# A change to a kernel

A Trainium2 kernel in raw Bass. Each change is traced through the code before it is run; then its result is given, and at the end why.

## The inputs

From the reference program:

~~~python
D_MODEL = 1024
BATCH = 1
SEQ = 512
DEPTH = 2
DEC_BATCH = 8
DEC_SEQ = 4
PAST_LEN = 4096
PAGE_SIZE = 128
CHUNK = 128
A_HEADS = 4
D_A = D_MODEL // 2
A_HEAD_DIM = D_A // A_HEADS
POOL_WINDOWS = (2, 4, 8, 16)
B_GROUPS = len(POOL_WINDOWS)
D_B = D_MODEL // 2
B_GROUP_DIM = D_B // B_GROUPS
POOL_HIST = max(POOL_WINDOWS) - 1
D_C = D_MODEL // 2
CONV_C = 31
D_D = D_MODEL // 2
CONV_D = 3
N_MEM = 256
MEM_HEADS = 4
MEM_HEAD_DIM = D_MODEL // MEM_HEADS
N_GROUPS = 4
EXPERTS_PER_GROUP = 4
N_EXPERTS = N_GROUPS * EXPERTS_PER_GROUP
TOP_K_INNER = 2
D_EXPERT = 512
DN_ALPHA = (2 * DEPTH) ** 0.25
DN_BETA = (8 * DEPTH) ** -0.25
N_EVEN = (DEPTH + 1) // 2
N_ODD = DEPTH // 2
LN_EPS = 1e-5
kernel_name = 'hybrid_gmlp_pool_conformer_shortconv_hmoe_step'
~~~

The reference program's inputs, by name, type and shape:

~~~text
x_prompt: float32 [1, 512, 1024]
x_sample: float32 [8, 4, 1024]
cache_mem_k: float32 [2, 8, 256, 4, 256]
cache_mem_v: float32 [2, 8, 256, 4, 256]
state_pool: float32 [1, 8, 15, 512]
state_conv_c: float32 [1, 8, 30, 512]
state_conv_d: float32 [1, 8, 2, 512]
mem_prompt: float32 [1, 256, 1024]
w_in_ab: float32 [1, 1024, 1536]
ln_v_g: float32 [1, 512]
ln_v_b: float32 [1, 512]
w_spatial: float32 [1, 4, 128, 128]
b_spatial: float32 [1, 4, 128]
w_pool: float32 [1, 4, 128, 128]
pool_scale: float32 [1, 512]
w_out_ab: float32 [1, 1024, 1024]
w_in_cd: float32 [1, 1024, 2560]
conv_c_w: float32 [1, 31, 512]
conv_c_b: float32 [1, 512]
ln_c_g: float32 [1, 512]
ln_c_b: float32 [1, 512]
conv_d_w: float32 [1, 3, 512]
w_out_cd: float32 [1, 1024, 1024]
w_q: float32 [2, 1024, 1024]
w_k: float32 [2, 1024, 1024]
w_v: float32 [2, 1024, 1024]
w_o: float32 [2, 1024, 1024]
w_group: float32 [2, 1024, 4]
b_group: float32 [2, 4]
w_router: float32 [2, 1024, 16]
b_router: float32 [2, 16]
w_gate: float32 [2, 16, 1024, 512]
w_up: float32 [2, 16, 1024, 512]
w_down: float32 [2, 16, 512, 1024]
ln_g: float32 [2, 3, 1024]
ln_b: float32 [2, 3, 1024]
~~~

## The kernel

This version passes the check below. Parts that the changes do not touch are left out, as marked.

~~~python
from contextlib import ExitStack
import concourse.bass as bass
from concourse import mybir
ALU = mybir.AluOpType
ACT = mybir.ActivationFunctionType
AX = mybir.AxisListType.X
F32 = mybir.dt.float32
F32R = mybir.dt.float32r
BF16 = mybir.dt.bfloat16
U32 = mybir.dt.uint32
I32 = mybir.dt.int32
P = 128
def trunk_kernel(nc, a, outs):
    D = a["x_prompt"].shape[2]
    SEQ = a["x_prompt"].shape[1]
    NB, TS = a["x_sample"].shape[0], a["x_sample"].shape[1]
# ... lines 17 to 19 left out
    EXPERTS, FF = a["w_gate"].shape[1], a["w_gate"].shape[3]
    GROUPS = a["w_group"].shape[2]
    PER = EXPERTS // GROUPS
    HIST = a["state_pool"].shape[2]
    HALF = D // 2
    TAPS_C, TAPS_D = a["conv_c_w"].shape[1], a["conv_d_w"].shape[1]
    HC, HDD = TAPS_C - 1, TAPS_D - 1
    KC = D // P
    G4 = HALF // P
    NS = NB * TS
    TOK = SEQ + NS
    TILES = SEQ // P + 1
    LASTT = TILES - 1
# ... lines 33 to 35 left out
    ALPHA = (2 * DEPTH) ** 0.25
    EPS = 1e-5
    QSCALE = HD ** -0.5
    SLOTS = P
    LEVELS = -(-TOK // SLOTS) - 1
    FURTHER = 2 * TOK // SLOTS
    RING = 4
# ... lines 43 to 63 left out
        kind = "spl" if dst_split else "plain"
# ... lines 65 to 127 left out
    def share(semaphore, stages):
        at = 0
# ... lines 130 to 157 left out
    with ExitStack() as ctx:
        def sb(name, shape, dt=F32):
            return ctx.enter_context(nc.sbuf_tensor(name, shape, dt))
        SIGS = {}
        def sig(name):
            name = SHARED.get(name, (name, 0))[0]
            if name not in SIGS:
                SIGS[name] = ctx.enter_context(nc.semaphore("s_" + name))
            return SIGS[name]
        def past(name):
            return SHARED.get(name, (name, 0))[1]
# ... lines 169 to 171 left out
        h = sb("h", [P, TILES, D])
        xhi = sb("xhi", [P, KC, TOK], F32R)
        xlo = sb("xlo", [P, KC, TOK], F32R)
        gb = sb("gb", [P, 2, D])
        ARENA = 11008
        arena = sb("arena", [P, ARENA])
        ident = sb("ident", [P, P])
# ... lines 179 to 189 stand in the diff
        pool_scale = sb("pool_scale", [P, G4])
        CROWS = TAPS_C + TAPS_D + 3
# ... lines 192 to 205 left out
        rt = sb("rt", [P, 8, TILES])
        rw = sb("rw", [P, TILES, 2])
        member = sb("member", [P, TILES, EXPERTS], BF16)
        rank = sb("rank", [P, TILES, EXPERTS])
# ... lines 210 to 221 stand in the diff
        mem_rows = area(0, 2048, "p (m n) -> p m n", m=MT)
        kv_rows = [area(4074 + 1024 * i, 1024) for i in range(2)]
        memT = area(2048, 2048, "p (k n) -> p k n", k=KC)
        kv2_rows = [area(4352 + 1024 * i, 1024) for i in range(2)]
        ZW, SW = HIST + SEQ, HIST + TS
        ZL = ZW + NB * SW
# ... lines 228 to 238 left out
        CW, CSW = HC + SEQ, HC + TS
        CL = CW + NB * CSW
# ... lines 241 to 245 left out
        DW, DSW = HDD + SEQ, HDD + TS
        DL = DW + NB * DSW
# ... lines 248 to 257 left out
        KT = [area(4352 + 2048 * i, 2048, "p (k m) -> p k m", k=KC) for i in range(2)]
# ... lines 259 to 262 left out
        xg = [area(1024 * i, 1024) for i in range(2)]
        silu = area(2048, 512)
        hid = area(2560, 512)
        both = area(5760, 2 * TILES * EXPERTS, "p (j t e) -> p j t e", j=2, t=TILES)
        ye = [area(3072 + 1024 * i, 1024) for i in range(2)]
        hit = [area(5120 + 320 * i, 320).bitcast(BF16).rearrange("p (t n) -> p t n", t=TILES) for i in range(2)]
        logitT = area(6400, 640, p=ROUTE)
        back = [[area(6400 + 2048 * i + 1024 * j, 1024) for j in range(2)] for i in range(2)]
        wr_rows = area(10496, KC * ROUTE, "p (k n) -> p k n", k=KC)
        xgT_hi = xhi[:, :, 0:P]
        xgT_lo = xlo[:, :, 0:P]
# ... lines 274 to 280 stand in the diff
        first_rank = area(10784, FURTHER)
# ... lines 282 to 284 left out
        own = area(10800, TILES * EXPERTS, "p (t e) -> p t e", t=TILES)
# ... lines 286 to 291 stand in the diff
        hidT = area(1024, 512, "p (k n) -> p k n", k=4)
# ... lines 293 to 296 left out
        A_, B_, C_, D_ = range(4)
# ... lines 298 to 300 left out
        def by_head(rows_of):
# ... lines 302 to 307 stand in the diff
            return pair_flat(i).rearrange("p (k n) -> p k n", k=KC)
        block = ctx.enter_context(nc.Block())
        def wait_release(eng, i, shift=0):
            if i >= RING:
                kind, value = ring_release[i - RING]
                eng.wait_ge(sig("lo_made" if kind == "spl" else "plain_used"), value + shift)
        def chained(eng, name):
            n = [0]
            def link(ins):
                n[0] += 1
                ins.then_inc(sig(name), 1)
                eng.wait_ge(sig(name), n[0])
            def mark(ins):
                n[0] += 1
                ins.then_inc(sig(name), 1)
                return n[0]
# ... lines 324 to 351 left out
        def again(l, name):
            return sig(f"again{l}_{name}")
# ... lines 354 to 356 left out
        def _(sp):
            sp.dma_start(mem_rows, a["mem_prompt"][0].rearrange("(m p) n -> p m n", p=P)).then_inc(sig("mem_landed"), 16)
            i_raw = 0
            for u in UNITS:
                if u[0] == "unit":
                    _, key, src, wait_kv = u
                    if wait_kv:
                        if key[1]:
                            sp.wait_ge(sig("tails_stored"), 16 * (1 + NB + 2 * MT))
                        else:
                            for par in range(2):
                                sp.wait_ge(sig(f"kv_stored{par}"), 16 * MT)
                    wait_release(sp, i_raw)
                    for dst, part in src(raw[i_raw % RING][:, :]):
                        sp.dma_start(dst, part).then_inc(sig(f"raw_landed{i_raw % RING}"), 16)
                    i_raw += 1
                    if key == ("wk0", 3):
                        sp.dma_start(h[:, 0:LASTT, :], a["x_prompt"][0].rearrange("(t p) n -> p t n", p=P)).then_inc(sig("x_landed"), 16)
# ... lines 375 to 382 stand in the diff
                    slot = (rb + k) % RING
                    if isinstance(e, int):
                        src = w[e]
                    else:
                        src = w[bass.ds(e, 1)].rearrange("a p k n -> (a p) k n")
                    sp.dma_start(raw[slot][:, :].rearrange("p (k n) -> p k n", k=src.shape[1]), src).then_inc(sig(f"raw_landed{slot}"), 16)
# ... lines 389 to 432 left out
        def _(pe):
# ... lines 434 to 458 left out
            def column_product(tag, name, u, o, pair):
# ... lines 460 to 463 left out
                for k in range(KC):
                    at = k * 256 + o * P
# ... lines 466 to 471 left out
            def half_columns(tag, name, half):
# ... lines 473 to 476 left out
                for o in range(2):
                    for k in range(KC):
                        at = k * 256 + o * P
# ... lines 480 to 495 left out
            def product_then_columns(tag, name, operands_ready, first_half, after_tile=None):
                for t in range(TILES + 1):
# ... lines 498 to 504 left out
                    if t == TILES:
                        pe.wait_ge(sig(tag + "_res"), past(tag + "_res") + TILES)
                        pe.wait_ge(sig(tag + "_hi"), past(tag + "_hi") + 3)
                        pe.wait_ge(sig(tag + "_lo"), past(tag + "_lo") + 3)
# ... lines 509 to 512 left out
            def small_operands():
                pe.wait_ge(sig("small_landed0"), 16 * N_SMALL[0])
                for g in range(G4):
                    mm = pe.transpose(ps[:, 4, g * P:(g + 1) * P], ws_rows[:, g, :], ident[:, :])
                mm.then_inc(sig("ws_tr"), 1)
# ... lines 518 to 524 stand in the diff
            pe.wait_ge(sig("mem_lo"), past("mem_lo") + MT)
            n = 0
# ... lines 527 to 741 left out
            def router(l):
# ... lines 743 to 749 left out
                pe.transpose(ps[0:1, 7, 0:1], ident[0:1, 0:1], ident[0:1, 0:1]).then_inc(again(l, "used"), 1)
                pe.wait_ge(sig(f"member{l}"), past(f"member{l}") + 1)
                for t in range(TILES + 1):
                    for tt in range(min(t + 1, TILES)):
                        mm = pe.matmul(ps[:, 3, t * EXPERTS:(t + 1) * EXPERTS], (before if tt == t else ones)[:, :], member[:, tt, :],
                                       start=(tt == 0), stop=(tt == min(t, LASTT)))
                mm.then_inc(sig(f"rank{l}_mm"), 1)
            def experts(l):
                sb_ = MOE_SPL[l]
                def find_tokens(c, i):
                    n = c + 2 * i
                    pe.wait_ge(sig(f"hit{l}"), past(f"hit{l}") + n + 1)
# ... lines 762 to 768 stand in the diff
                    pe.wait_ge(sig(f"gathered{c % 2}"), 16 * (l * EXPERTS // 2 + c // 2 + 1) + 16 * i)
# ... lines 770 to 776 stand in the diff
                        s = (sb_ + k0 + q) % RING
                        pe.wait_ge(sig("hi_made"), unit_value(sb_, k0 + q, i))
                        pe.wait_ge(sig("lo_made"), unit_value(sb_, k0 + q, i))
                        for kk in range(k_unit):
                            k = q * k_unit + kk
                            for n, (x, w) in enumerate(((hi, whi), (lo, whi), (hi, wlo))):
                                for half in range(nbanks):
                                    at = (kk * nbanks + half) * 512
# ... lines 785 to 787 left out
                def step(c, i):
                    n, k = c + 2 * i, first_unit(c)
                    if c < EXPERTS:
                        pe.wait_ge(sig(f"xg{l}_hi"), past(f"xg{l}_hi") + n + 1)
                        pe.wait_ge(sig(f"xg{l}_lo"), past(f"xg{l}_lo") + n + 1)
                        if c:
                            pe.wait_ge(sig(f"hid{l}"), past(f"hid{l}") + n)
                        expert_product(k, i, 0, xgT_hi, xgT_lo, 4, 1)
                        expert_product(k + 2, i, 1, xgT_hi, xgT_lo, 4, 1)
# ... lines 797 to 802 stand in the diff
                        if c > 1:
                            pe.wait_ge(sig(f"ye{l}"), past(f"ye{l}") + n - 1)
                        expert_product(k, i, 2, hidT_hi, hidT_lo, 2, 2)
                    if c < EXPERTS:
                        pe.wait_ge(sig(f"hid{l}"), past(f"hid{l}") + n + 1)
                        if c:
                            pe.wait_ge(sig(f"hid{l}_lo"), past(f"hid{l}_lo") + n)
# ... lines 810 to 817 stand in the diff
                gathered_columns(0, 0)
# ... lines 819 to 827 left out
            def further(l):
                pe.wait_ge(sig(f"ye{l}"), past(f"ye{l}") + EXPERTS)
                pe.wait_ge(sig(f"hid{l}_lo"), past(f"hid{l}_lo") + EXPERTS)
                pe.wait_ge(sig(f"tok{l}"), past(f"tok{l}") + EXPERTS)
                n = further_blocks(pe, l)
# ... lines 833 to 839 stand in the diff
                    mm.then_inc(again(l, "tr"), 1)
# ... lines 841 to 847 stand in the diff
                    for part in range(2):
                        for q in range(2):
                            pe.wait_ge(again(l, f"landed{q}"), 32 + 48 * i)
                            for kk in range(4):
                                mm = pe.matmul(ps[:, part, :], rowsT[:, 4 * q + kk, :], again_slot(l, 2 * part + q)[:, 512 * kk:512 * kk + 512],
                                               start=(q == 0 and kk == 0), stop=(q == 1 and kk == 3))
                            mm.then_inc(again(l, "used"), 1)
                    pe.wait_ge(again(l, "hid"), 1 + i)
# ... lines 856 to 859 left out
                    for q in range(2):
                        pe.wait_ge(again(l, f"landed{q}"), 48 + 48 * i)
                        for kk in range(2):
                            for half in range(2):
                                at = 1024 * kk + 512 * half
# ... lines 865 to 1002 left out
        def _(act):
# ... lines 1004 to 1150 left out
            def make_hi_moe(l, k, i):
                r, s = MOE_RAW[l] + k, MOE_SPL[l] + k
                act.wait_ge(sig(f"raw_landed{r % RING}"), LANDED[r] + 48 * i)
                act.wait_ge(sig("split_used"), s - RING + 1 + 12 * i)
                act.activation(whi[s % RING][:, :], raw[r % RING][:, :], ACT.Copy).then_inc(sig("hi_made"), 1)
# ... lines 1156 to 1168 left out
            def experts(l):
                def gathered_hi(c, i):
                    n = c + 2 * i
                    act.wait_ge(sig(f"xg{l}_tr"), past(f"xg{l}_tr") + n + 1)
                    act.activation(xgT_hi, pair_chunks(C_), ACT.Copy).then_inc(sig(f"xg{l}_hi"), 1)
                def step(c, i):
                    n, k = c + 2 * i, first_unit(c)
                    if c < EXPERTS:
                        own, nxt = ahead(c)
                        for kk in own:
                            make_hi_moe(l, kk, i)
                        act.wait_ge(sig("split_used"), unit_value(MOE_SPL[l], k + 1, i))
# ... lines 1181 to 1191 stand in the diff
                        par = (c - 1) % 2
                        act.wait_ge(sig("split_used"), unit_value(MOE_SPL[l], down, i))
                        if c > 2:
                            act.wait_ge(sig(f"y{par}_stored"), 16 * (l * EXPERTS // 2 + (c - 1) // 2) + 16 * i)
                        elif l:
                            act.wait_ge(sig(f"y{par}_stored"), 16 * l * EXPERTS // 2)
                        act.activation(ye[par], pair_flat(B_), ACT.Copy).then_inc(sig(f"ye{l}"), 1)
# ... lines 1199 to 1209 stand in the diff
                    step(c, 0)
                with act.Fori(0, EXPERTS // 2 - 3) as i:
# ... lines 1212 to 1216 left out
            def further(l):
                act.wait_ge(sig(f"hid{l}"), past(f"hid{l}") + EXPERTS)
# ... lines 1219 to 1230 left out
            def conv_small():
# ... lines 1232 to 1237 left out
                at = 0
# ... lines 1239 to 1326 left out
        def _(dve):
# ... lines 1328 to 1337 left out
            def statistics(tag, t, m, pieces):
                for n, piece in enumerate(pieces):
                    ins = dve.bn_stats(bn[0:m, n, :], piece)
# ... lines 1341 to 1357 left out
            for g in range(G4):
                ins = dve.tensor_copy(zT[:, g, ZW:ZL].rearrange("p (b s) -> p b s", b=NB)[:, :, 0:HIST],
# ... lines 1360 to 1368 left out
            def pool_group(g):
# ... lines 1370 to 1379 left out
                dve.scalar_tensor_tensor(pz[:, g, SEQ:TOK].rearrange("p (b s) -> p b s", b=NB), s_s, 1.0 / w, z_s, ALU.mult, ALU.subtract)
                link(dve.tensor_tensor(pz[:, g, 0:w - 1], cur[:, HIST:HIST + w - 1], inv_count[:, 0:w - 1], ALU.mult))
                dve.tensor_tensor(pz[:, g, 0:w - 1], pz[:, g, 0:w - 1], zT[:, g, HIST:HIST + w - 1], ALU.subtract).then_inc(sig("pooled"), 1)
            def pooled_lo():
                for g in range(G4):
                    bank = 2 * ((g + 1) % 2)
                    dve.wait_ge(sig("b_hi"), g + 1)
                    dve.scalar_tensor_tensor(xlo[:, G4 + g, 0:SEQ], ps[:, bank, :], pool_scale[:, g:g + 1],
# ... lines 1388 to 1394 stand in the diff
                    m = rows(t)
# ... lines 1396 to 1407 left out
                if t >= 1:
# ... lines 1409 to 1412 left out
                    for g in range(G4):
                        u = uv[tt % 2][0:m, g * P:(g + 1) * P]
                        ins = dve.scalar_tensor_tensor(u, ps[0:m, 4 + tt % 2, g * P:(g + 1) * P], bias[0:m, g:g + 1], u, ALU.add, ALU.mult)
# ... lines 1416 to 1424 left out
            def residual_norm(tag, t, psum_ready):
# ... lines 1426 to 1428 left out
                ins = dve.scalar_tensor_tensor(hv, hv, ALPHA, pair_flat((t + odd(tag)) % 2)[0:m, :], ALU.mult, ALU.add)
# ... lines 1430 to 1444 left out
            def key_copy(l, n):
                key = ("k", l) if n == 0 else ("ks", l, n - 1)
                dst = KT[n % 2]
# ... lines 1448 to 1513 left out
            def router(l):
# ... lines 1515 to 1538 left out
                for j in range(2):
                    ins = dve.tensor_tensor(both[:, j, :, :].rearrange("p t (g k) -> p t g k", g=GROUPS),
# ... lines 1541 to 1543 left out
                dve.tensor_tensor(rt[:, 4, :], rt[:, 3, :], rt[:, 2, :], ALU.subtract).then_inc(sig(f"expert{l}_shift"), 1)
                dve.wait_ge(sig(f"rank{l}_mm"), past(f"rank{l}_mm") + 1)
# ... lines 1546 to 1548 left out
                dve.tensor_scalar(rank[:, :, :], rank[:, :, :], -1.0, None, ALU.add).then_inc(sig(f"ranked{l}"), 1)
            def weights_and_slots(l):
                dve.wait_ge(sig(f"group{l}_exp"), past(f"group{l}_exp") + 1)
                dve.wait_ge(sig(f"expert{l}_exp"), past(f"expert{l}_exp") + 1)
                link(dve.tensor_reduce(rt[:, 1, :], group_exp, AX, ALU.add))
                dve.reciprocal(rt[:, 1, :], rt[:, 1, :])
                link(dve.tensor_scalar(rt[:, 6, :], rt[:, 5, :], 1.0, None, ALU.add))
                link(dve.reciprocal(rt[:, 6, :], rt[:, 6, :]))
                link(dve.tensor_tensor(rw[:, :, 0], rt[:, 6, :], rt[:, 1, :], ALU.mult))
                link(dve.tensor_tensor(rw[:, :, 1], rt[:, 5, :], rw[:, :, 0], ALU.mult))
                by_expert = [P, TILES, EXPERTS]
# ... lines 1560 to 1580 stand in the diff
                    n = c + 2 * i
# ... lines 1582 to 1589 stand in the diff
                    lo_of(xgT_lo, pair_chunks(C_), xgT_hi).then_inc(sig(f"xg{l}_lo"), 1)
# ... lines 1591 to 1612 stand in the diff
                hits(0, 0)
                hits(1, 0)
                tokens(0, 0)
                tokens(1, 0)
# ... lines 1617 to 1627 left out
            def list_blocks(l):
# ... lines 1629 to 1636 left out
                for n in range(4):
                    src, dst, d = total[n % 2], total[(n + 1) % 2], 2 ** n
# ... lines 1639 to 1649 left out
                link(dve.tensor_reduce(first_rank, nth, AX, ALU.add))
                link(dve.tensor_scalar(first_rank, first_rank, 1.0, float(SLOTS), ALU.add, ALU.mult))
                link(dve.tensor_tensor(nth, is_of, iota[:, 0:EXPERTS].unsqueeze(1).to_broadcast(table), ALU.mult))
                with nc.allow_low_precision(reason="whole numbers below 16"):
                    link(dve.tensor_reduce(block_expert[:, :], nth[0:1, :, :], AX, ALU.add))
# ... lines 1655 to 1661 stand in the diff
                    def step(ins):
                        done[0] += 1
                        ins.then_inc(again(l, "own"), 1)
                        dve.wait_ge(again(l, "own"), done[0] + 6 * i)
                    expert = is_of[:, bass.ds(i, 1), :].to_broadcast([P, TILES, EXPERTS])
                    step(dve.tensor_tensor(own, rank[:, :, :], expert, ALU.mult))
                    step(dve.tensor_reduce(own_rank, own, AX, ALU.add))
# ... lines 1669 to 1672 left out
                    dve.tensor_tensor(hit_f, iota[:, :].unsqueeze(1).to_broadcast(marks), own_rank.unsqueeze(2).to_broadcast(marks),
                                      ALU.is_equal).then_inc(again(l, "hit"), 1)
                    dve.wait_ge(again(l, "tok_mm"), 1 + i)
                    with nc.allow_low_precision(reason="whole numbers below 1024"):
                        dve.tensor_reduce(tok_of[0][:, :], ps[:, 7, 0:2], AX, ALU.add).then_inc(again(l, "tok"), 1)
# ... lines 1678 to 1686 left out
                    dve.tensor_tensor(hid, silu, ps[:, 1, :], ALU.mult).then_inc(again(l, "hid"), 1)
# ... lines 1688 to 1694 left out
                        dve.scalar_tensor_tensor(hv, pair_flat(t % 2)[0:m, :], own_gate[0:m, t:t + 1], hv, ALU.mult, ALU.add).then_inc(again(l, "added"), 1)
                    dve.wait_ge(again(l, "added"), 1 + TILES + TILES * i)
                    dve.tensor_copy(spare, own_rank[:, 0:1]).then_inc(again(l, "own"), 1)
# ... lines 1698 to 1851 left out
        def _(pool):
            link = chained(pool, "pool_chain")
            consts = sig("consts")
            link(pool.memset(ident[:, :], 0.0))
            pool.affine_select(out=ident[:, :], in_=ident[:, :], compare_op=ALU.not_equal, fill=1.0, base=0,
                               pattern=[[-1, P]], channel_multiplier=1).then_inc(consts, 1)
            link(pool.memset(before[:, :], 1.0))
            pool.affine_select(out=before[:, :], in_=before[:, :], compare_op=ALU.is_gt, fill=0.0, base=0,
# ... lines 1860 to 1868 stand in the diff
            link(pool.memset(valid[:, :], 1.0))
            pool.affine_select(out=valid[:, LASTT:TILES], in_=valid[:, LASTT:TILES], compare_op=ALU.is_ge, fill=0.0, base=NS - 1,
                               pattern=[[0, 1]], channel_multiplier=-1).then_inc(consts, 1)
            def load_gb(g, b):
                n = g.shape[0]
# ... lines 1874 to 1879 left out
            def add_bias(tag, t, m, out, bias):
                pool.wait_ge(sig(tag + "_gain"), past(tag + "_gain") + t + 1)
                pool.tensor_tensor(out, out, bias, ALU.add).then_inc(sig(tag + "_row"), 1)
            load_gb(a["ln_v_g"][0], a["ln_v_b"][0])
            n = 0
            for out in (o_memk, o_memv):
# ... lines 1886 to 1889 left out
                if n == MT:
                    pool.wait_ge(sig("ws_copied"), past("ws_copied") + 1)
                    pool.affine_select(out=wsT, in_=wsT, compare_op=ALU.is_ge, fill=0.0, base=0,
                                       pattern=[[0, G4], [1, P]], channel_multiplier=-1).then_inc(sig("ws_masked"), 1)
# ... lines 1894 to 1907 left out
            for g in range(G4):
                ins = pool.tensor_copy(flat[:, 0, g, :].rearrange("p (b s) -> p b s", b=NB), zT[:, g, ZW:ZL].rearrange("p (b s) -> p b s", b=NB)[:, :, HIST:])
            ins.then_inc(sig("z_flat"), 1)
            pool.dma_start(o_pool_s[0][:, 0:HIST - TS, :], a["state_pool"][0][:, TS:HIST, :]).then_inc(sig("stored"), 16)
            pool.wait_ge(sig("stored"), 16 * 2)
# ... lines 1913 to 1923 left out
            def experts(l):
                def gather(c, i):
                    n = c + 2 * i
# ... lines 1927 to 1948 stand in the diff
                pool.tensor_tensor(wait_mark[:, 1 + l:2 + l], minus_half[0:1, :], minus_half[0:1, :], ALU.add).then_inc(again(l, "marked"), 1)
                n = further_blocks(pool, l)
                def one_block(i):
# ... lines 1952 to 1958 stand in the diff
                    with pool.Fori(1, FURTHER) as i:
                        with pool.If(n > i):
                            one_block(i)
            def combine(l):
                tag = f"moe{l}"
                pool.wait_ge(sig(f"slots{l}"), past(f"slots{l}") + 1)
                for par in range(2):
                    pool.wait_ge(sig(f"y{par}_stored"), 16 * (l + 1) * EXPERTS // 2)
                def fetch(t):
                    m = rows(t)
# ... lines 1969 to 1975 stand in the diff
                    if t < TILES:
# ... lines 1977 to 1984 left out
                    if l == DEPTH - 1:
                        pool.wait_ge(sig(tag + "_row"), past(tag + "_row") + t)
                        out = y_prompt[0, (t - 1) * P:t * P, :] if t - 1 < LASTT else y_sample.rearrange("b t n -> (b t) n")
                        pool.dma_start(out, h[0:m, t - 1, :]).then_inc(sig("stored"), 16)
            def conv_layer():
                for t in range(TILES):
                    if t == 0:
                        pool.wait_ge(sig("cx"), G4)
                        for g in range(G4):
                            ins = pool.tensor_copy(flat[:, 0, g, :].rearrange("p (b s) -> p b s", b=NB), gluT[:, g, CW:CL].rearrange("p (b s) -> p b s", b=NB)[:, :, HC:])
                        ins.then_inc(sig("flat_ready"), 1)
                        for g in range(G4):
                            ins = pool.tensor_copy(flat[:, 1, g, 0:NB * HDD].rearrange("p (b s) -> p b s", b=NB), cxT[:, g, DW:DL].rearrange("p (b s) -> p b s", b=NB)[:, :, DSW - HDD:])
                        ins.then_inc(sig("flat_ready"), 1)
                    reciprocal_deviation("c", t, rows(t))
                pool.dma_start(o_cc_s[0][:, 0:HC - TS, :], a["state_conv_c"][0][:, TS:HC, :]).then_inc(sig("stored"), 16)
            stores = 2
            for l in range(DEPTH):
                if l:
                    conv_layer()
# ... lines 2005 to 2010 stand in the diff
                pool.dma_start(wr_rows[:, :, GROUPS:ROUTE], a["w_router"][l].rearrange("(k p) n -> p k n", p=P)).then_inc(sig("wr_landed"), 16)
                with nc.allow_non_contiguous_dma(reason="20 words"):
# ... lines 2013 to 2017 left out
                pool.dma_start(h_dram[0:SEQ, :].rearrange("(t p) n -> p t n", p=P), h[:, 0:LASTT, :]).then_inc(sig("h_stored"), 16)
                pool.dma_start(h_dram[SEQ:TOK, :], h[0:NS, LASTT, :]).then_inc(sig("h_stored"), 16)
                next_gb(f"moe{l}", l, 2, [])
                pool.wait_ge(sig(f"o{l}_lo"), past(f"o{l}_lo") + TILES)
                pool.memset(logitT[:, TOK:TILES * P], 0.0).then_inc(sig(f"lg{l}_zeroed"), 1)
# ... lines 2023 to 2041 left out
def kernel(**inputs):
# ... lines 2043 to 2047 left out
    arrays, ins, outs = {}, {}, []
    for name in _INS:
        x = _np.ascontiguousarray(inputs[name])
        arrays[f"in_{name}_dram"] = x
        ins[name] = nc.dram_tensor(f"in_{name}_dram", x.shape, _mybir.dt.from_np(x.dtype), kind="ExternalInput").ap()
    shapes = _out_shapes(arrays and {n: arrays[f"in_{n}_dram"] for n in _INS})
    for i, shape in enumerate(shapes):
        outs.append(nc.dram_tensor(f"out_{i}_dram", tuple(shape), _mybir.dt.float32, kind="ExternalOutput").ap())
# ... lines 2056 to 2058 left out
~~~

## The check

Each version is built for the chip and then run in the instruction-level simulator with its race detector on. The run must end, and the outputs must be finite and agree with the reference within bounds. A version can fail by a data race, a semaphore race, a deadlock, NaN or inf, wrong values, a read of memory that it has not written, or a refusal by the build. The simulator fills memory that was never written with NaN and refuses most reads of bytes that still belong to an earlier tile.

## Change 1, to the kernel above

~~~diff
--- before.py
+++ after.py
@@ -179,11 +179,12 @@
         iota = sb("iota", [P, P])
         before = sb("before", [P, P], BF16)
         ones = sb("ones", [P, P], BF16)
-        tok2 = sb("tok2", [P, TILES, 2], BF16)
+        NOBODY = 2048
+        nobody = sb("nobody", [P, 3], BF16)
+        tok3 = [sb(f"tok3_{i}", [P, TILES, 3], BF16) for i in range(2)]
         valid = sb("valid", [P, TILES])
         minus_half = sb("minus_half", [P, 1])
         falling = sb("falling", [P, 4])
-        slot0 = sb("slot0", [P, EXPERTS])
         inv_count = sb("inv_count", [P, HIST + 1])
         b_rows = sb("b_rows", [P, G4])
         b_rows_s = sb("b_rows_s", [NS, G4])
@@ -210,12 +211,11 @@
         wait_mark = sb("wait_mark", [1, 3])
         blocks = sb("blocks", [1, 1], I32)
         block_expert = sb("block_expert", [1, FURTHER], I32)
-        slot_f = sb("slot_f", [P, TILES, 2])
-        slot_of = sb("slot_of", [P, TILES, 2], U32)
-        tok_of = [sb(f"tok_of{i}", [P, 1], U32) for i in range(2)]
+        indices = sb("indices", [P, 8], U32)
+        row_next, row_mid, row_of, tok_of = [[indices[:, 2 * n + i:2 * n + i + 1] for i in range(2)] for n in range(4)]
         ps = ctx.enter_context(nc.psum_tensor("ps", [P, 8, 512], F32))
         h_dram = nc.dram_tensor("h_rows", [TOK, D], F32, kind="Internal").ap()
-        y_dram = nc.dram_tensor("expert_rows", [EXPERTS * SLOTS, D], F32, kind="Internal").ap()
+        y_dram = nc.dram_tensor("expert_rows", [2 * TOK, D], F32, kind="Internal").ap()
         def area(at, n, pattern=None, p=P, **kw):
             v = arena[0:p, at:at + n]
             return v.rearrange(pattern, **kw) if pattern else v
@@ -274,7 +274,6 @@
         hidT_hi = xhi[:, 0:4, P:2 * P]
         hidT_lo = xlo[:, 0:4, P:2 * P]
         kept = area(5920, TILES * EXPERTS, "p (t e) -> p t e", t=TILES)
-        slot_value = area(6000, TILES * EXPERTS, "p (t e) -> p t e", t=TILES)
         gates = lgt[:, :, 0:EXPERTS]
         tok2_f = lgt[:, :, EXPERTS:EXPERTS + 2]
         is_of = area(10656, FURTHER * EXPERTS, "p (j e) -> p j e", j=FURTHER)
@@ -286,6 +285,7 @@
         own_rank = area(10912, TILES)
         own_gate = area(10920, TILES)
         spare = area(10928, 1)
+        no_rows = area(10656, 256)
         group_exp = area(10936, TILES * GROUPS, "p (t g) -> p t g", t=TILES)
         hit_f = area(5120, TILES * P, "p (t n) -> p t n", t=TILES)
         rowsT = area(4096, 1024, "p (k n) -> p k n", k=KC)
@@ -302,6 +302,9 @@
             return rows_of.rearrange("p c (h n) -> p c h n", h=HEADS)
         def head_columns(x):
             return x[:, :, cols(LASTT)].rearrange("p (h c) n -> p c h n", h=HEADS)
+        def unit_rows(x, k):
+            u, kk = divmod(k, KC // 2)
+            return x.rearrange("p (u r k) -> p u k r", u=2, k=KC // 2)[:, u, kk, :]
         def pair_flat(i):
             return PAIR[i].rearrange("p b n -> p (b n)")
         def pair_chunks(i):
@@ -375,8 +378,8 @@
                         sp.dma_start(h[0:NS, LASTT, :], a["x_sample"].rearrange("b t n -> (b t) n")).then_inc(sig("x_landed"), 16)
                     continue
                 l, rb = u[1], i_raw
-                w_gate = a["w_gate"][l].rearrange("e (u k p) n -> u e p k n", u=2, p=P)
-                w_up = a["w_up"][l].rearrange("e (u k p) n -> u e p k n", u=2, p=P)
+                w_gate = a["w_gate"][l].rearrange("e (u p k) n -> u e p k n", u=2, p=P)
+                w_up = a["w_up"][l].rearrange("e (u p k) n -> u e p k n", u=2, p=P)
                 w_down = a["w_down"][l].rearrange("e (u k p) n -> u e p k n", u=2, p=P)
                 def expert_load(k, i, w, e):
                     wait_release(sp, rb + k, 12 * i)
@@ -518,7 +521,7 @@
                 for g in range(G4):
                     mm = pe.transpose(ps[:, 5, g * P:g * P + NB * HIST], pool_rows[:, g * P:(g + 1) * P], ident[0:NB * HIST, 0:NB * HIST])
                 mm.then_inc(sig("hist_tr"), 1)
-            pe.wait_ge(sig("consts"), 9)
+            pe.wait_ge(sig("consts"), 10)
             for m in range(MT):
                 to_columns("mem", m, P, mem_rows[:, m, :], lambda: pe.wait_ge(sig("mem_landed"), 16))
             pe.wait_ge(sig("mem_hi"), past("mem_hi") + MT)
@@ -762,7 +765,8 @@
                     if c:
                         pe.wait_ge(sig(f"tok{l}"), past(f"tok{l}") + n)
                     for t in range(TILES):
-                        mm = pe.matmul(ps[:, 7, 0:2], hit[c % 2][:, t, :], tok2[:, t, :], start=(t == 0), stop=(t == LASTT))
+                        mm = pe.matmul(ps[:, 7, 0:3], hit[c % 2][:, t, :], tok3[c % 2][:, t, :], start=(t == 0), stop=False)
+                    mm = pe.matmul(ps[:, 7, 0:3], ones[:, :], nobody[:, :], start=False, stop=True)
                     mm.then_inc(sig(f"tok{l}_mm"), 1)
                 def gathered_columns(c, i):
                     n = c + 2 * i
@@ -770,7 +774,7 @@
                     if c:
                         pe.wait_ge(sig(f"xg{l}_lo"), past(f"xg{l}_lo") + n)
                     for k in range(KC):
-                        mm = pe.transpose(pair_chunks(C_)[:, k, :], xg[c % 2][:, k * P:(k + 1) * P], ident[:, :])
+                        mm = pe.transpose(pair_chunks(C_)[:, k, :], unit_rows(xg[c % 2], k), ident[:, :])
                     mm.then_inc(sig(f"xg{l}_tr"), 1)
                 def expert_product(k0, i, bank, hi, lo, k_unit, nbanks):
                     for q in range(2):
@@ -797,6 +801,8 @@
                         k += 4
                     if c < EXPERTS - 1:
                         gathered_columns(c + 1, i)
+                    if c < EXPERTS - 2:
+                        find_tokens(c + 2, i)
                     if c:
                         pe.wait_ge(sig(f"hid{l}_hi"), past(f"hid{l}_hi") + n)
                         pe.wait_ge(sig(f"hid{l}_lo"), past(f"hid{l}_lo") + n)
@@ -810,8 +816,6 @@
                         for k in range(4):
                             mm = pe.transpose(ps[:, 6, k * P:(k + 1) * P], hid[:, k * P:(k + 1) * P], ident[:, :])
                         mm.then_inc(sig(f"hid{l}_tr"), 1)
-                    if c < EXPERTS - 2:
-                        find_tokens(c + 2, i)
                 pe.wait_ge(sig(f"ranked{l}"), past(f"ranked{l}") + 1)
                 find_tokens(0, 0)
                 find_tokens(1, 0)
@@ -833,7 +837,8 @@
                 def one_block(i):
                     pe.wait_ge(again(l, "hit"), 1 + i)
                     for t in range(TILES):
-                        mm = pe.matmul(ps[:, 7, 0:2], hit_f[:, t, :], tok2_f[:, t, :], start=(t == 0), stop=(t == LASTT))
+                        mm = pe.matmul(ps[:, 7, 0:2], hit_f[:, t, :], tok2_f[:, t, :], start=(t == 0), stop=False)
+                    mm = pe.matmul(ps[:, 7, 0:2], ones[:, :], nobody[:, 0:2], start=False, stop=True)
                     mm.then_inc(again(l, "tok_mm"), 1)
                     for t in range(TILES):
                         mm = pe.transpose(pair_flat(C_)[:, t * P:(t + 1) * P], hit_f[:, t, :], ident[:, :])
@@ -841,7 +846,7 @@
                     pe.wait_ge(again(l, "copied"), 1 + 4 * i)
                     pe.wait_ge(again(l, "gathered"), 16 + 16 * i)
                     for k in range(KC):
-                        mm = pe.transpose(pair_chunks(C_)[:, k, :], xg[0][:, k * P:(k + 1) * P], ident[:, :])
+                        mm = pe.transpose(pair_chunks(C_)[:, k, :], unit_rows(xg[0], k), ident[:, :])
                     mm.then_inc(again(l, "tr"), 1)
                     pe.wait_ge(again(l, "copied"), 2 + 4 * i)
                     pe.wait_ge(again(l, "added"), 1 + TILES * i)
@@ -1181,11 +1186,10 @@
                         if c:
                             act.wait_ge(sig(f"hid{l}"), past(f"hid{l}") + n)
                         act.activation(silu, ps[:, 0, :], ACT.Silu).then_inc(sig(f"silu{l}"), 1)
-                        for kk in nxt[0:2]:
-                            make_hi_moe(l, kk, i)
                         if c < EXPERTS - 1:
+                            make_hi_moe(l, nxt[0], i)
                             gathered_hi(c + 1, i)
-                        for kk in nxt[2:]:
+                        for kk in nxt[1 if c < EXPERTS - 1 else 0:]:
                             make_hi_moe(l, kk, i)
                     if c:
                         down = k + 5 if c < EXPERTS else k + 1
@@ -1199,11 +1203,6 @@
                     if c < EXPERTS:
                         act.wait_ge(sig(f"hid{l}_tr"), past(f"hid{l}_tr") + n + 1)
                         act.activation(hidT_hi, ps[:, 6, :].rearrange("p (k n) -> p k n", k=4), ACT.Copy).then_inc(sig(f"hid{l}_hi"), 1)
-                    if c:
-                        act.wait_ge(sig(f"ye{l}"), past(f"ye{l}") + n)
-                        e = n - 1
-                        dst = y_dram[bass.ds(e * SLOTS, P), :] if not isinstance(e, int) else y_dram[e * SLOTS:e * SLOTS + P, :]
-                        act.dma_start(dst, ye[par]).then_inc(sig(f"y{par}_stored"), 16)
                 gathered_hi(0, 0)
                 step(0, 0)
                 for c in range(1, 3):
@@ -1388,7 +1387,7 @@
                                              xhi[:, G4 + g, 0:SEQ].bitcast(F32), ALU.mult, ALU.subtract)
                     dve.scalar_tensor_tensor(xlo[:, G4 + g, SEQ:TOK], ps[:, bank + 1, 0:NS], pool_scale[:, g:g + 1],
                                              xhi[:, G4 + g, SEQ:TOK].bitcast(F32), ALU.mult, ALU.subtract).then_inc(sig("b_lo"), 1)
-            dve.wait_ge(sig("consts"), 9)
+            dve.wait_ge(sig("consts"), 10)
             link(dve.reciprocal(inv_count[:, :], inv_count[:, :]))
             for t in range(TILES + 1):
                 if t < TILES:
@@ -1560,21 +1559,24 @@
                 dve.tensor_tensor(gates, both[:, 0, :, :], rw[:, :, 0:1].to_broadcast(by_expert), ALU.mult)
                 link(dve.tensor_tensor(kept, both[:, 1, :, :], rw[:, :, 1:2].to_broadcast(by_expert), ALU.mult))
                 link(dve.tensor_tensor(gates, gates, kept, ALU.add))
-                dve.tensor_scalar(kept, rank[:, :, :], SLOTS - 0.5, None, ALU.is_lt)
-                link(dve.tensor_tensor(slot_value, rank[:, :, :], slot0[:, :].unsqueeze(1).to_broadcast(by_expert), ALU.add))
+                link(dve.tensor_scalar(kept, rank[:, :, :], SLOTS - 0.5, None, ALU.is_lt))
                 for j in range(2):
-                    link(dve.tensor_tensor(both[:, j, :, :], both[:, j, :, :], kept, ALU.mult))
-                    link(dve.tensor_reduce(rt[:, 6, :], both[:, j, :, :], AX, ALU.add))
-                    link(dve.tensor_tensor(rw[:, :, j], rw[:, :, j], rt[:, 6, :], ALU.mult))
-                    link(dve.tensor_tensor(both[:, j, :, :], both[:, j, :, :], slot_value, ALU.mult))
-                    link(dve.tensor_reduce(slot_f[:, :, j], both[:, j, :, :], AX, ALU.add))
-                dve.tensor_copy(slot_of[:, :, :], slot_f[:, :, :]).then_inc(sig(f"slots{l}"), 1)
+                    ins = dve.tensor_tensor(both[:, j, :, :], both[:, j, :, :], kept, ALU.mult)
+                link(ins)
+                for j in range(2):
+                    ins = dve.tensor_reduce(rt[:, 6 + j, :], both[:, j, :, :], AX, ALU.add)
+                link(ins)
+                for j in range(2):
+                    ins = dve.tensor_tensor(rw[:, :, j], rw[:, :, j], rt[:, 6 + j, :], ALU.mult)
+                ins.then_inc(sig(f"slots{l}"), 1)
             def experts(l):
                 def hits(c, i):
                     n = c + 2 * i
                     if c >= 2:
                         dve.wait_ge(sig(f"tok{l}_mm"), past(f"tok{l}_mm") + n - 1)
-                    r = rank[:, :, n:n + 1] if isinstance(n, int) else rank[:, :, bass.ds(n, 1)]
+                    r, second = ((rank[:, :, n:n + 1], both[:, 1, :, n:n + 1]) if isinstance(n, int) else
+                                 (rank[:, :, bass.ds(n, 1)], both[:, 1, :, bass.ds(n, 1)]))
+                    dve.scalar_tensor_tensor(tok3[c % 2][:, :, 2:3], second, float(TOK), tok3[c % 2][:, :, 0:1], ALU.mult, ALU.add)
                     dve.tensor_tensor(hit[c % 2], iota[:, :].unsqueeze(1).to_broadcast([P, TILES, P]), r.to_broadcast([P, TILES, P]),
                                       ALU.is_equal).then_inc(sig(f"hit{l}"), 1)
                 def tokens(c, i):
@@ -1582,8 +1584,13 @@
                     dve.wait_ge(sig(f"tok{l}_mm"), past(f"tok{l}_mm") + n + 1)
                     if c >= 2:
                         dve.wait_ge(sig(f"gathered{c % 2}"), 16 * (l * EXPERTS // 2 + c // 2) + 16 * i)
-                    with nc.allow_low_precision(reason="whole numbers below 1024"):
+                    with nc.allow_low_precision(reason="whole numbers up to 2048"):
+                        dve.tensor_reduce(row_next[c % 2][:, :], ps[:, 7, 1:3], AX, ALU.add)
                         dve.tensor_reduce(tok_of[c % 2][:, :], ps[:, 7, 0:2], AX, ALU.add).then_inc(sig(f"tok{l}"), 1)
+                def rows_of(c, i):
+                    if c >= 2 or l:
+                        dve.wait_ge(sig(f"y{c % 2}_stored"), 16 * (l * EXPERTS // 2 + c // 2) + 16 * i)
+                    dve.tensor_copy(row_of[c % 2][:, :], row_mid[c % 2][:, :])
                 def gathered_lo(c, i):
                     n = c + 2 * i
                     dve.wait_ge(sig(f"xg{l}_hi"), past(f"xg{l}_hi") + n + 1)
@@ -1591,22 +1598,26 @@
                 def step(c, i):
                     n, k = c + 2 * i, first_unit(c)
                     own, nxt = ahead(c)
-                    if c and c < EXPERTS - 1:
-                        tokens(c + 1, i)
                     make_lo_moe(l, own[0], i)
+                    ins = dve.tensor_copy(row_mid[c % 2][:, :], row_next[c % 2][:, :])
                     if c < EXPERTS - 2:
                         hits(c + 2, i)
-                    for kk in own[1:] + nxt[0:2]:
+                    else:
+                        link(ins)
+                    for kk in own[1:] + nxt[0:1]:
                         make_lo_moe(l, kk, i)
                     dve.wait_ge(sig("split_used"), unit_value(MOE_SPL[l], k + 3, i))
                     dve.wait_ge(sig(f"silu{l}"), past(f"silu{l}") + n + 1)
                     if c:
                         dve.wait_ge(sig(f"hid{l}_tr"), past(f"hid{l}_tr") + n)
                     dve.tensor_tensor(hid, silu, ps[:, 1, :], ALU.mult).then_inc(sig(f"hid{l}"), 1)
+                    if c < EXPERTS - 2:
+                        tokens(c + 2, i)
                     if c < EXPERTS - 1:
                         gathered_lo(c + 1, i)
-                    for kk in nxt[2:]:
+                    for kk in nxt[1:]:
                         make_lo_moe(l, kk, i)
+                    rows_of(c, i)
                     dve.wait_ge(sig(f"hid{l}_hi"), past(f"hid{l}_hi") + n + 1)
                     lo_of(hidT_lo, ps[:, 6, :].rearrange("p (k n) -> p k n", k=4), hidT_hi).then_inc(sig(f"hid{l}_lo"), 1)
                 dve.wait_ge(sig(f"ranked{l}"), past(f"ranked{l}") + 1)
@@ -1655,7 +1666,7 @@
                 dve.tensor_copy(blocks[:, :], upto[0:1, EXPERTS - 1:EXPERTS]).then_inc(sig(f"listed{l}"), 1)
             def further(l):
                 dve.wait_ge(sig(f"scaled{l}"), past(f"scaled{l}") + TILES)
-                dve.tensor_copy(tok2_f, tok2[:, :, :]).then_inc(again(l, "added"), 1)
+                dve.tensor_copy(tok2_f, tok3[0][:, :, 0:2]).then_inc(again(l, "added"), 1)
                 n = further_blocks(dve, l)
                 def one_block(i):
                     done = [0]
@@ -1860,9 +1871,12 @@
                                pattern=[[1, P]], channel_multiplier=-1).then_inc(consts, 1)
             pool.memset(ones[:, :], 1.0).then_inc(consts, 1)
             pool.iota(iota[:, :], pattern=[[1, P]], base=0, channel_multiplier=0, allow_small_or_imprecise_dtypes=True).then_inc(consts, 1)
-            pool.iota(tok2[:, :, 0], pattern=[[P, TILES]], base=0, channel_multiplier=0, allow_small_or_imprecise_dtypes=True)
-            pool.iota(tok2[:, :, 1], pattern=[[0, TILES]], base=0, channel_multiplier=1, allow_small_or_imprecise_dtypes=True).then_inc(consts, 1)
-            pool.iota(slot0[:, :], pattern=[[SLOTS, EXPERTS]], base=0, channel_multiplier=0, allow_small_or_imprecise_dtypes=True).then_inc(consts, 1)
+            link(pool.memset(nobody[:, :], 0.0))
+            pool.memset(nobody[0:1, 0:1], float(NOBODY))
+            pool.memset(nobody[0:1, 2:3], float(NOBODY)).then_inc(consts, 1)
+            for i in range(2):
+                pool.iota(tok3[i][:, :, 0], pattern=[[P, TILES]], base=-NOBODY, channel_multiplier=0, allow_small_or_imprecise_dtypes=True)
+                pool.iota(tok3[i][:, :, 1], pattern=[[0, TILES]], base=0, channel_multiplier=1, allow_small_or_imprecise_dtypes=True).then_inc(consts, 1)
             pool.iota(inv_count[:, :], pattern=[[1, HIST + 1]], base=1, channel_multiplier=0, allow_small_or_imprecise_dtypes=True).then_inc(consts, 1)
             pool.iota(falling[:, :], pattern=[[-1, 4]], base=4, channel_multiplier=0, allow_small_or_imprecise_dtypes=True)
             pool.memset(minus_half[:, :], -0.5).then_inc(consts, 1)
@@ -1927,22 +1941,34 @@
                     pool.wait_ge(sig(f"tok{l}"), past(f"tok{l}") + n + 1)
                     if c >= 2:
                         pool.wait_ge(sig(f"xg{l}_tr"), past(f"xg{l}_tr") + n - 1)
-                    if l or c:
-                        pool.wait_ge(sig("marked"), l * EXPERTS + n)
+                    mark((c if c < 4 else 2 * c - 3) + 4 * i)
+                    pool.indirect_dma_start(xg[c % 2], None, h_dram, bass.IndirectOffsetOnAxis(tok_of[c % 2][:, 0:1], 0),
+                                            bounds_check=TOK - 1, oob_is_err=False).then_inc(sig(f"gathered{c % 2}"), 16)
+                def mark(done):
+                    if l or not isinstance(done, int) or done:
+                        pool.wait_ge(sig("marked"), 2 * l * EXPERTS + done)
                     pool.tensor_tensor(wait_mark[:, 0:1], minus_half[0:1, :], minus_half[0:1, :], ALU.add).then_inc(sig("marked"), 1)
-                    pool.indirect_dma_start(xg[c % 2], None, h_dram, bass.IndirectOffsetOnAxis(tok_of[c % 2][:, 0:1], 0)).then_inc(sig(f"gathered{c % 2}"), 16)
+                def store(c, i):
+                    n, par = c + 2 * i, c % 2
+                    pool.wait_ge(sig(f"hid{l}_lo"), past(f"hid{l}_lo") + n + 1)
+                    pool.wait_ge(sig(f"ye{l}"), past(f"ye{l}") + n + 1)
+                    mark((2 * c + 4 if c < EXPERTS - 3 else c + EXPERTS) + 4 * i)
+                    pool.indirect_dma_start(y_dram, bass.IndirectOffsetOnAxis(row_of[par][:, 0:1], 0), ye[par], None,
+                                            bounds_check=2 * TOK - 1, oob_is_err=False).then_inc(sig(f"y{par}_stored"), 16)
                 def step(c, i):
-                    if c < EXPERTS - 1:
-                        gather(c + 1, i)
+                    if c < EXPERTS - 2:
+                        gather(c + 2, i)
+                    if c:
+                        store(c - 1, i)
                 pool.wait_ge(sig("h_stored"), 32 * (l + 1))
                 gather(0, 0)
                 gather(1, 0)
-                for c in range(1, 3):
+                for c in range(3):
                     step(c, 0)
                 with pool.Fori(0, EXPERTS // 2 - 3) as i:
                     step(3, i)
                     step(4, i)
-                for c in range(EXPERTS - 3, EXPERTS - 1):
+                for c in range(EXPERTS - 3, EXPERTS + 1):
                     step(c, 0)
             def further(l):
                 pool.wait_ge(sig(f"xg{l}_tr"), past(f"xg{l}_tr") + EXPERTS)
@@ -1952,7 +1978,8 @@
                     pool.wait_ge(again(l, "tok"), 1 + i)
                     pool.wait_ge(again(l, "marked"), 1 + i)
                     pool.tensor_tensor(wait_mark[:, 1 + l:2 + l], minus_half[0:1, :], minus_half[0:1, :], ALU.add).then_inc(again(l, "marked"), 1)
-                    pool.indirect_dma_start(xg[0], None, h_dram, bass.IndirectOffsetOnAxis(tok_of[0][:, 0:1], 0)).then_inc(again(l, "gathered"), 16)
+                    pool.indirect_dma_start(xg[0], None, h_dram, bass.IndirectOffsetOnAxis(tok_of[0][:, 0:1], 0),
+                                            bounds_check=TOK - 1, oob_is_err=False).then_inc(again(l, "gathered"), 16)
                 with pool.If(n > 0):
                     one_block(0)
                 with pool.If(n > 1):
@@ -1969,7 +1996,8 @@
                     if t >= 2:
                         pool.wait_ge(sig(tag + "_combined"), past(tag + "_combined") + t - 1)
                     for j in range(2):
-                        pool.indirect_dma_start(back[t % 2][j][0:m, :], None, y_dram, bass.IndirectOffsetOnAxis(slot_of[0:m, t, j:j + 1], 0)).then_inc(sig(f"back_landed{t % 2}"), 16)
+                        at = j * TOK + t * P
+                        pool.dma_start(back[t % 2][j][0:m, :], y_dram[at:at + m, :]).then_inc(sig(f"back_landed{t % 2}"), 16)
                 fetch(0)
                 fetch(1)
                 for t in range(TILES + 1):
@@ -2005,6 +2033,12 @@
                     stores += 1
                     next_gb("out1", 1, 0, [("tails_stored", 16 * (1 + NB + 2 * MT + 3 + NB))])
                 norm_tiles(f"out{l}")
+                if l == 0:
+                    link(pool.memset(no_rows, 0.0))
+                    empty = y_dram.rearrange("r (q n) -> (r q) n", n=256).rearrange("(p s) n -> p s n", p=P)
+                    pool.dma_start(empty, no_rows.unsqueeze(1).to_broadcast([P, empty.shape[1], 256])).then_inc(sig("stored"), 16)
+                    stores += 1
+                    pool.wait_ge(sig("stored"), 16 * stores)
                 if l:
                     pool.wait_ge(sig("lg0_copied"), past("lg0_copied") + 1)
                 pool.dma_start(wr_rows[:, :, 0:GROUPS], a["w_group"][l].rearrange("(k p) n -> p k n", p=P)).then_inc(sig("wr_landed"), 16)
~~~

### Trace

1. The diff in order:
- Adds `nobody` [P,3], two `tok3` [P,5,3] and `indices` [P,8]. Drops `tok2`, `slot0`, `slot_f`, `slot_of`.
- `y_dram` becomes 2*TOK rows. `no_rows` is area(10656,256). `unit_rows` is new.
- Gate and up weights are read as `(u p k)`.
- `consts` waits go from 9 to 10.
- `find_tokens` is 3 columns wide with a `nobody` matmul (bank 7), and is issued earlier.
- The ACT order changes, and its y store moves to Pool as a scatter.
- DVE: `weights_and_slots`, `hits`, `tokens`, `rows_of` and the `step` order change.
- Pool: constants, `mark`, `store`, the step range, bounded gathers, a plain `fetch`, and a zero fill on `stored`.

2. Does `consts` reach 10? ident 1, before 2, ones 3, iota 4, nobody 5, tok3 6 and 7, inv_count 8, minus_half 9, valid 10. Yes.

3. Are the token numbers exact in BF16? TOK = 512+32 = 544. Column 0 is 128t-2048: -2048, -1920, ..., -1536, all multiples of 128. Column 2 adds 544 for second choices: -1504 = -47*32, down in magnitude to -992 = -31*32. All fit 8 significant bits. A filled slot gets +2048 from `ones` times `nobody` (one nonzero row), giving 128t, p and second*544+128t. An empty slot gives 2048, 0, 2048. Sums of 2048 exceed TOK-1 = 543 and 2*TOK-1 = 1087, so both DMAs skip that row.

4. Does `second` survive until `hits`? `both` occupies 5760..5920. The hit buffers end at 5760, `ye` ends at 5120, `kept` starts at 5920. Multiplying `both` by `kept` changes only tokens of rank 128 and up, which hit no slot. `both` is no longer multiplied by a slot value. `rt[:, 7, :]` is the last of 8 rows, legal. The last ops before each dependent group are linked.

5. WAR on `tok3[c%2]` column 2: `hits(c)` first waits tok_mm >= n-1, which is the product of expert n-2. For c<2 of layer 1, `tokens` had waited for all 16 products of layer 0. PE sees `hit` on the later DVE instruction, so the column is written before.

6. A skipped row leaves old bytes in `xg`. Are they initialised? `mem_rows` = area(0,2048) was loaded on 128 partitions with 2*1024 words, covering both `xg` buffers. Stale rows become separate token columns, and their outputs are skipped by the scatter. In `further` those slots have zero hit entries against finite stale rows. No NaN source is printed.

7. Feature permutation: weights put row u*512+4p+kk at partition p, unit u, chunk kk. `unit_rows` with k=4, r=128 picks column u*512+4r+kk. They match for k=0 (0,4,...,508), k=5 (513,517,...), k=7 (515,519,...). w_down is unchanged, as is the hid transpose. The block loads of `further` in SP are left out; the printed names suit the new layout.

8. Index pipeline. `tokens(c+2)` in step c writes `row_next`; step c has already copied `row_next` to `row_mid`. `rows_of(c)` waits y stored 16*(8l+c//2)+16i, which is every earlier store of that parity, then writes `row_of`. The Trainium skill warns that a DVE read-after-write needs a semaphore. Mid to of: for c<14 the tok_mm wait of `tokens(c+2)` depends on `hit(c+2)`, issued after the copy; for c>=14 `link(ins)` waits. Next to mid: `gathered_lo(c)` waited xg_hi, behind the gather that waited `tok`. Both close.

9. Marks: gathers 0, 1, 2, 3 use 0, 1, 2, 3; store 0 uses 4; gather 4 uses 5; store 1 uses 6. Loop trip 0: gather 5 at 7, store 2 at 8, gather 6 at 9, store 3 at 10. Middle trip i=2: 15..18. Last trip i=4: 23..26, gather 14 and store 11 included. Then gather 15 at 27, store 12 at 28, stores 13, 14, 15 at 29, 30, 31. That totals 32, the stride 2*EXPERTS per layer. Each parity gets 8 stores, so combine's 128*(l+1) is reached.

10. Deadlock test at step c. PE `gathered_columns(c+1)` needs gather c+1, issued in Pool step c-1 after `tokens(c+1)` of DVE step c-1. `find_tokens(c+2)` needs `hit` c+3, early in DVE step c, and `tok` c+2 from DVE step c-1. DVE `tokens(c+2)` follows `hid`, and its PE product now stands before the down product. Units nxt[1:] are made after `tokens` and after `gathered_hi(c+1)`, and the products of the next step need them. Store(c-2) needs hid_lo c-1 (DVE step c-2) and ye c-1 (ACT step c-1). `rows_of(c)` needs that store, behind only gather(c+1) on Pool. No cycle. At c=15 ACT makes all of nxt with no gather in between. The body of `ahead` is left out; the printed slices keep its order.

11. Could the store race with ACT or DVE? Pool waits hid_lo n+1, issued on DVE after `rows_of(c)`, and ye n+1. ACT's retained wait y stored (c-1)//2 guards reuse of `ye`. The removed ACT DMA had only its own ye wait, now on Pool. Gather(c+2) waits xg_tr c+1, so expert c has been transposed.

12. Are two scatters in flight a race? Store(c) is not ordered after store(c-1) of the other parity. Row choice*544+token is unique per token and choice, and empty rows are out of bounds, so touched bytes are disjoint. A check that took the whole `y_dram` operand would object; the printed lines cannot settle that.

13. Zero fill: 1088*4 = 4352 rows of 256, 34 per partition. `link` waits for the memset, and `stored` is waited at 16*3 before anything else. `no_rows` 10656..10912 starts where `wr_rows` ends (10496+160) and precedes the later use of `is_of` and `own`. Overflowed choices read zero or old finite rows and have weight zero. `fetch` reads j*544+128t, the rows the scatter used; the last tile reads 32 rows up to 1088.

14. In `further`, `tok2_f` copies the offset columns and the BF16 `nobody` product restores 2048 in the same bank-7 group. The copied operand and the `stop` on the last matmul agree.

15. No step produced a fault. The riskiest access is the unordered scatter into `y_dram`, closed by the unique row number in `hits`; next is `row_of`, closed by the y stored wait in `rows_of`. The forecast is that the version passes, with residual doubt about how the detector treats scatters and about unprinted arena neighbours.

Verdict before the run: it passes the check (chance of passing: 77 in 100).

### Result

The version passed the check. It also gave the right result on a Trainium2 chip.

## Why change 1 passed

A near version failed with a data race:

~~~text
RaceCondition: Single-core race (core 0)
READ(indices) without proper synchronization with prior op WRITE(indices) which is DVE instruction #554, but this READ is only synchronized with DVE instructions through #553.
Prior Instruction I-10544 : DVE TensorCopy out=[dt.uint32@indices_set+3:[[8, 128], [1, 1]]] in=[dt.uint32@indices_set+1:[[8, 128], [1, 1]]] 
Current Instruction I-10558 : DVE TensorCopy wait:S[s_y1_stored]>=112 out=[dt.uint32@indices_set+5:[[8, 128], [1, 1]]] in=[dt.uint32@indices_set+3:[[8, 128], [1, 1]]] 
~~~

From that version to this one:

~~~diff
--- before.py
+++ after.py
@@ -1600,7 +1600,9 @@
                     own, nxt = ahead(c)
                     make_lo_moe(l, own[0], i)
-                    dve.tensor_copy(row_mid[c % 2][:, :], row_next[c % 2][:, :])
+                    ins = dve.tensor_copy(row_mid[c % 2][:, :], row_next[c % 2][:, :])
                     if c < EXPERTS - 2:
                         hits(c + 2, i)
+                    else:
+                        link(ins)
                     for kk in own[1:] + nxt[0:1]:
                         make_lo_moe(l, kk, i)
~~~

The tightest place is the three-stage row index on DVE. In `step`, `row_mid` is copied from `row_next`, and `rows_of` later reads `row_mid` into `row_of`. The Trainium skill's VectorE page says that queue order alone does not make such a read safe.

For c below 14, the copy precedes `hits(c + 2, i)`. The later `tokens(c + 2, i)` waits on `tok{l}_mm`, whose PE product needed that hit, so the copy is finished. Steps 14 and 15 have neither call, and there `link(ins)` increments the chain semaphore and waits on it.

The near version lacks only that link. Its message names the pair: I-10544 writes `indices` column 3 from column 1 (`row_mid[1]` from `row_next[1]`), and I-10558 copies column 3 to column 5 (`row_of[1]`). The wait `s_y1_stored>=112` is 16*7, which is c = 15 in layer 0. That wait covers earlier odd-parity stores, not the new copy: DVE was known only through #553, and the write is #554. Why c = 14 was not reported first is unsettled, since `ahead` and `make_lo_moe` are left out. Likely its lo work for the next expert waits on PE progress that covers the copy.

The trace in hindsight. Step 8 decided it: it named both protections of the mid-to-of copy, the `tok{l}_mm` wait below c = 14 and `link(ins)` from 14 on. Step 15 credits `row_of` only to the y stored wait. That wait protects the overwrite of `row_of`, while step 8 holds the reason for the read of `row_mid`. The marks (0 to 31), the 34 fill rows per partition and the BF16 multiples recount correctly. Steps 6, 7, 10 and 13 lean on left-out lines for other arena users, the block loads or the order from `ahead`. The pass settles step 12's doubt for the checker on this input: the scatters raised no race. The chip result was right as well.

To carry over. When a DVE value is handed through small copies in a software pipeline, check each copy-to-copy read for a wait that covers the writer, and repeat the check in the last steps, where the guarded calls that supplied the wait drop out.
